# Reordered tail of the gate phase: spread of the last gather dots, and hand-over of the first value group on the vector and scalar engines

A Trainium2 kernel in raw Bass, reviewed for correctness before it was run.

## The reference

~~~python
import math
import jax
import jax.numpy as jnp
from jax import lax
import numpy as np
D_MODEL = 1024
BATCH = 1
SEQ = 512
DEPTH = 1
DEC_BATCH = 8
DEC_SEQ = 4
PAST_LEN = 256
PAGE_SIZE = 128
HEAD_DIM = 64
N_HEADS_FOX = 8
N_HEADS_DIL = 8
W_FOX = N_HEADS_FOX * HEAD_DIM
W_DIL = N_HEADS_DIL * HEAD_DIM
D_MIX = W_FOX + W_DIL
N_IN = 3 * W_FOX + 3 * W_DIL + N_HEADS_FOX
DIL_CONFIGS = ((128, 1), (512, 4), (2048, 16))
MAX_WINDOW = 2048
Q_BLOCK = 128
N_BUCKETS = 32
MAX_DISTANCE = 2048
N_KEYS = 128
N_EXPERTS = N_KEYS * N_KEYS
PEER_HEADS = 8
PEER_TOPK = 16
D_QUERY = 256
PEER_BLOCK = 256
RMS_EPS = 1e-6
FORGET_BIAS_INIT = 3.0
kernel_name = "hymba_fox_dilated_peer_step"
def rmsnorm(x, g):
    x32 = x.astype(jnp.float32)
    y = x32 * lax.rsqrt(jnp.mean(x32 * x32, axis=-1, keepdims=True) + RMS_EPS)
    return (y * g.astype(jnp.float32)).astype(x.dtype)
def t5_bucket(dist):
    exact = N_BUCKETS // 2
    d32 = jnp.maximum(dist, 1).astype(jnp.float32)
    large = exact + (jnp.log(d32 / exact) / math.log(MAX_DISTANCE / exact) * (N_BUCKETS - exact)).astype(jnp.int32)
    return jnp.where(dist < exact, dist, jnp.minimum(large, N_BUCKETS - 1))
def dilation_bias(rel_bias, window, dil):
    span = window // dil
    dist = jnp.arange(span + 1, dtype=jnp.int32) * dil
    return rel_bias[t5_bucket(dist)].astype(jnp.float32)
def split_projection(xn, w_in, b_f):
    z = xn @ w_in
    lead = z.shape[:-1]
    cuts = [W_FOX, 2 * W_FOX, 3 * W_FOX, 3 * W_FOX + W_DIL, 3 * W_FOX + 2 * W_DIL, 3 * W_FOX + 3 * W_DIL]
    qa, ka, va, qb, kb, vb, fz = jnp.split(z, cuts, axis=-1)
    fox = lambda t: t.reshape(*lead, N_HEADS_FOX, HEAD_DIM)
    dil = lambda t: t.reshape(*lead, N_HEADS_DIL, HEAD_DIM)
    logf = jax.nn.log_sigmoid(fz.astype(jnp.float32) + b_f.astype(jnp.float32))
    return fox(qa), fox(ka), fox(va), dil(qb), dil(kb), dil(vb), logf
def fox_prompt(q, k, v, logf):
    b, s, h, dh = q.shape
    nb = s // Q_BLOCK
    scale = dh ** -0.5
    k32 = k.astype(jnp.float32)
    v32 = v.astype(jnp.float32)
    cum_t = jnp.cumsum(logf, axis=1).transpose(0, 2, 1)
    q_blocks = q.reshape(b, nb, Q_BLOCK, h, dh).transpose(1, 0, 2, 3, 4)
    c_blocks = cum_t.reshape(b, h, nb, Q_BLOCK).transpose(2, 0, 1, 3)
    k_pos = jnp.arange(s)
    def block(args):
        qi, ci, bi = args
        sc = jnp.einsum("bqhd,bkhd->bhqk", qi.astype(jnp.float32), k32) * scale
        sc = sc + ci[..., :, None] - cum_t[:, :, None, :]
        q_pos = bi * Q_BLOCK + jnp.arange(Q_BLOCK)
        sc = jnp.where(k_pos[None, :] <= q_pos[:, None], sc, -jnp.inf)
        p = jax.nn.softmax(sc, axis=-1)
        return jnp.einsum("bhqk,bkhd->bqhd", p, v32)
    o = lax.map(block, (q_blocks, c_blocks, jnp.arange(nb)))
    return o.transpose(1, 0, 2, 3, 4).reshape(b, s, h, dh)
def fox_sample(q, k_new, v_new, logf_new, k_past, v_past, logf_past):
    past = k_past.shape[1]
    n_new = q.shape[1]
    scale = q.shape[-1] ** -0.5
    q32 = q.astype(jnp.float32)
    cum = jnp.cumsum(jnp.concatenate([logf_past.astype(jnp.float32), logf_new], axis=1), axis=1).transpose(0, 2, 1)
    sc = jnp.concatenate([
        jnp.einsum("bqhd,bkhd->bhqk", q32, k_past.astype(jnp.float32)),
        jnp.einsum("bqhd,bkhd->bhqk", q32, k_new.astype(jnp.float32))], axis=-1) * scale
    sc = sc + cum[:, :, past:, None] - cum[:, :, None, :]
    q_pos = past + jnp.arange(n_new)
    k_pos = jnp.arange(past + n_new)
    sc = jnp.where(k_pos[None, :] <= q_pos[:, None], sc, -jnp.inf)
    p = jax.nn.softmax(sc, axis=-1)
    return (jnp.einsum("bhqk,bkhd->bqhd", p[..., :past], v_past.astype(jnp.float32))
            + jnp.einsum("bhqk,bkhd->bqhd", p[..., past:], v_new.astype(jnp.float32)))
def dilated_prompt_branch(q, k, v, bias, window, dil):
    b, s, h, dh = q.shape
    span = window // dil
    n = s // dil
    nb = -(-n // Q_BLOCK)
    n_pad = nb * Q_BLOCK
    def residue(t):
        return t.reshape(b, n, dil, h, dh).transpose(0, 2, 1, 3, 4)
    qr = jnp.pad(residue(q), ((0, 0), (0, 0), (0, n_pad - n), (0, 0), (0, 0)))
    qr = qr.reshape(b, dil, nb, Q_BLOCK, h, dh).astype(jnp.float32)
    def key_windows(t):
        tr = jnp.pad(residue(t), ((0, 0), (0, 0), (Q_BLOCK, n_pad - n), (0, 0), (0, 0)))
        tr = tr.reshape(b, dil, nb + 1, Q_BLOCK, h, dh)
        return jnp.concatenate([tr[:, :, :-1], tr[:, :, 1:]], axis=3).astype(jnp.float32)
    kw = key_windows(k)
    vw = key_windows(v)
    sc = jnp.einsum("brcqhd,brckhd->brchqk", qr, kw) * dh ** -0.5
    i = jnp.arange(Q_BLOCK)[:, None]
    j = jnp.arange(2 * Q_BLOCK)[None, :]
    dist = Q_BLOCK + i - j
    band = (dist >= 0) & (dist <= span)
    real = (jnp.arange(nb)[:, None, None] >= 1) | (j >= Q_BLOCK)[None]
    mask = band[None] & real
    sc = sc + bias[jnp.clip(dist, 0, span)].transpose(2, 0, 1)
    sc = jnp.where(mask[:, None], sc, -jnp.inf)
    m = jnp.max(sc, axis=-1, keepdims=True)
    p = jnp.exp(sc - m)
    den = jnp.sum(p, axis=-1)
    o = jnp.einsum("brchqk,brckhd->brcqhd", p / den[..., None], vw)
    lse = (m[..., 0] + jnp.log(den)).transpose(0, 1, 2, 4, 3)
    o = o.reshape(b, dil, n_pad, h, dh)[:, :, :n].transpose(0, 2, 1, 3, 4).reshape(b, s, h, dh)
    lse = lse.reshape(b, dil, n_pad, h)[:, :, :n].transpose(0, 2, 1, 3).reshape(b, s, h)
    return o, lse
def combine_dilations(outs, lses):
    w = jax.nn.softmax(jnp.stack(lses, axis=0), axis=0)
    return jnp.sum(w[..., None] * jnp.stack(outs, axis=0), axis=0)
def dilated_prompt(q, k, v, rel_bias):
    outs, lses = [], []
    for window, dil in DIL_CONFIGS:
        o, l = dilated_prompt_branch(q, k, v, dilation_bias(rel_bias, window, dil), window, dil)
        outs.append(o)
        lses.append(l)
    return combine_dilations(outs, lses)
def dilated_sample(q, k_ext, v_ext, n_buf, rel_bias):
    n_new = q.shape[1]
    dh = q.shape[-1]
    q32 = q.astype(jnp.float32)
    outs, lses = [], []
    for window, dil in DIL_CONFIGS:
        span = window // dil
        idx = n_buf + jnp.arange(n_new)[:, None] - jnp.arange(span + 1)[None, :] * dil
        valid = idx >= 0
        idx = jnp.maximum(idx, 0)
        kg = jnp.take(k_ext, idx, axis=1).astype(jnp.float32)
        vg = jnp.take(v_ext, idx, axis=1).astype(jnp.float32)
        sc = jnp.einsum("bqhd,bqjhd->bhqj", q32, kg) * dh ** -0.5
        sc = sc + dilation_bias(rel_bias, window, dil).T[:, None, :]
        sc = jnp.where(valid, sc, -jnp.inf)
        m = jnp.max(sc, axis=-1, keepdims=True)
        p = jnp.exp(sc - m)
        den = jnp.sum(p, axis=-1)
        outs.append(jnp.einsum("bhqj,bqjhd->bqhd", p / den[..., None], vg))
        lses.append((m[..., 0] + jnp.log(den)).transpose(0, 2, 1))
    return combine_dilations(outs, lses)
def merge_heads(o_fox, o_dil, g_fox, g_dil, w_out, dtype):
    lead = o_fox.shape[:-2]
    y = jnp.concatenate([rmsnorm(o_fox.reshape(*lead, W_FOX), g_fox),
                         rmsnorm(o_dil.reshape(*lead, W_DIL), g_dil)], axis=-1)
    return (y.astype(dtype) @ w_out).astype(dtype)
def peer(xn, w_query, sub_keys, u_tab, v_tab):
    lead = xn.shape[:-1]
    x2 = xn.reshape(-1, D_MODEL)
    t = x2.shape[0]
    nblk = -(-t // PEER_BLOCK)
    xb = jnp.pad(x2, ((0, nblk * PEER_BLOCK - t), (0, 0))).reshape(nblk, PEER_BLOCK, D_MODEL)
    half = D_QUERY // 2
    k1 = sub_keys[0].astype(jnp.float32)
    k2 = sub_keys[1].astype(jnp.float32)
    def block(xt):
        q = (xt @ w_query).astype(jnp.float32).reshape(PEER_BLOCK, PEER_HEADS, D_QUERY)
        s1 = jnp.einsum("thc,nc->thn", q[..., :half], k1)
        s2 = jnp.einsum("thc,nc->thn", q[..., half:], k2)
        v1, i1 = lax.top_k(s1, PEER_TOPK)
        v2, i2 = lax.top_k(s2, PEER_TOPK)
        cand = (v1[..., :, None] + v2[..., None, :]).reshape(PEER_BLOCK, PEER_HEADS, PEER_TOPK * PEER_TOPK)
        cidx = (i1[..., :, None] * N_KEYS + i2[..., None, :]).reshape(PEER_BLOCK, PEER_HEADS, PEER_TOPK * PEER_TOPK)
        top, pos = lax.top_k(cand, PEER_TOPK)
        eidx = jnp.take_along_axis(cidx, pos, axis=-1)
        g = jax.nn.softmax(top, axis=-1)
        hid = jnp.einsum("thkd,td->thk", u_tab[eidx].astype(jnp.float32), xt.astype(jnp.float32))
        a = g * jax.nn.gelu(hid, approximate=False)
        return jnp.einsum("thk,thkd->td", a, v_tab[eidx].astype(jnp.float32))
    out = lax.map(block, xb).reshape(nblk * PEER_BLOCK, D_MODEL)[:t]
    return out.reshape(*lead, D_MODEL).astype(xn.dtype)
def setup_inputs(seed: int = 0) -> dict:
    key = jax.random.key(seed)
    ks = jax.random.split(key, 24)
    f32 = jnp.float32
    n_pages = PAST_LEN // PAGE_SIZE
    n_used = DEC_BATCH * n_pages
    n_pool = n_used + max(1, n_used // 4)
    win_buf = min(MAX_WINDOW, PAST_LEN)
    def nrm(k, shape, scale):
        return jax.random.normal(k, shape, f32) * scale
    return {
        "x_prompt": nrm(ks[0], (BATCH, SEQ, D_MODEL), 1.0),
        "x_sample": nrm(ks[1], (DEC_BATCH, DEC_SEQ, D_MODEL), 1.0),
        "cache_k_fox": nrm(ks[2], (DEPTH, n_pool, PAGE_SIZE, N_HEADS_FOX, HEAD_DIM), 1.0),
        "cache_v_fox": nrm(ks[3], (DEPTH, n_pool, PAGE_SIZE, N_HEADS_FOX, HEAD_DIM), 1.0),
        "cache_logf_fox": jax.nn.log_sigmoid(FORGET_BIAS_INIT + nrm(ks[4], (DEPTH, n_pool, PAGE_SIZE, N_HEADS_FOX), 1.0)),
        "cache_k_win": nrm(ks[5], (DEPTH, DEC_BATCH, win_buf, N_HEADS_DIL, HEAD_DIM), 1.0),
        "cache_v_win": nrm(ks[6], (DEPTH, DEC_BATCH, win_buf, N_HEADS_DIL, HEAD_DIM), 1.0),
        "page_table": jax.random.permutation(ks[7], n_pool)[:n_used].reshape(DEC_BATCH, n_pages).astype(jnp.int32),
        "g_attn": 1.0 + nrm(ks[8], (DEPTH, D_MODEL), 0.02),
        "w_in": nrm(ks[9], (DEPTH, D_MODEL, N_IN), D_MODEL ** -0.5),
        "b_fgate": FORGET_BIAS_INIT + nrm(ks[10], (DEPTH, N_HEADS_FOX), 0.1),
        "g_out_fox": 1.0 + nrm(ks[11], (DEPTH, W_FOX), 0.02),
        "g_out_dil": 1.0 + nrm(ks[12], (DEPTH, W_DIL), 0.02),
        "w_out": nrm(ks[13], (DEPTH, D_MIX, D_MODEL), D_MIX ** -0.5),
        "rel_bias": nrm(ks[14], (N_BUCKETS, N_HEADS_DIL), 0.5),
        "g_ffn": 1.0 + nrm(ks[15], (DEPTH, D_MODEL), 0.02),
        "w_query": nrm(ks[16], (DEPTH, D_MODEL, PEER_HEADS * D_QUERY), D_MODEL ** -0.5),
        "sub_keys": nrm(ks[17], (DEPTH, 2, N_KEYS, D_QUERY // 2), (D_QUERY // 2) ** -0.5),
        "u_experts": nrm(ks[18], (DEPTH, N_EXPERTS, D_MODEL), D_MODEL ** -0.5),
        "v_experts": nrm(ks[19], (DEPTH, N_EXPERTS, D_MODEL), (PEER_HEADS * PEER_TOPK) ** -0.5),
        "g_final": 1.0 + nrm(ks[20], (D_MODEL,), 0.02),
    }
def reference(x_prompt, x_sample, cache_k_fox, cache_v_fox, cache_logf_fox, cache_k_win, cache_v_win,
              page_table, g_attn, w_in, b_fgate, g_out_fox, g_out_dil, w_out, rel_bias, g_ffn,
              w_query, sub_keys, u_experts, v_experts, g_final):
    hp = x_prompt
    hs = x_sample
    n_dec = x_sample.shape[0]
    win_prompt = min(MAX_WINDOW, x_prompt.shape[1])
    n_buf = cache_k_win.shape[2]
    kfp, vfp, lfp, kfs, vfs, lfs, kwp, vwp, kws, vws = [], [], [], [], [], [], [], [], [], []
    for l in range(DEPTH):
        qa, ka, va, qb, kb, vb, lf = split_projection(rmsnorm(hp, g_attn[l]), w_in[l], b_fgate[l])
        o_fox = fox_prompt(qa, ka, va, lf)
        o_dil = dilated_prompt(qb, kb, vb, rel_bias)
        hp = hp + merge_heads(o_fox, o_dil, g_out_fox[l], g_out_dil[l], w_out[l], hp.dtype)
        hp = hp + peer(rmsnorm(hp, g_ffn[l]), w_query[l], sub_keys[l], u_experts[l], v_experts[l])
        kfp.append(ka)
        vfp.append(va)
        lfp.append(lf)
        kwp.append(kb[:, -win_prompt:])
        vwp.append(vb[:, -win_prompt:])
        qa, ka, va, qb, kb, vb, lf = split_projection(rmsnorm(hs, g_attn[l]), w_in[l], b_fgate[l])
        k_past = cache_k_fox[l][page_table].reshape(n_dec, -1, N_HEADS_FOX, HEAD_DIM)
        v_past = cache_v_fox[l][page_table].reshape(n_dec, -1, N_HEADS_FOX, HEAD_DIM)
        lf_past = cache_logf_fox[l][page_table].reshape(n_dec, -1, N_HEADS_FOX)
        o_fox = fox_sample(qa, ka, va, lf, k_past, v_past, lf_past)
        o_dil = dilated_sample(qb, jnp.concatenate([cache_k_win[l], kb], axis=1),
                               jnp.concatenate([cache_v_win[l], vb], axis=1), n_buf, rel_bias)
        hs = hs + merge_heads(o_fox, o_dil, g_out_fox[l], g_out_dil[l], w_out[l], hs.dtype)
        hs = hs + peer(rmsnorm(hs, g_ffn[l]), w_query[l], sub_keys[l], u_experts[l], v_experts[l])
        kfs.append(ka)
        vfs.append(va)
        lfs.append(lf)
        kws.append(kb)
        vws.append(vb)
    y_prompt = rmsnorm(hp, g_final)
    y_sample = rmsnorm(hs, g_final)
    return (y_prompt, y_sample,
            jnp.stack(kfp), jnp.stack(vfp), jnp.stack(lfp),
            jnp.stack(kfs), jnp.stack(vfs), jnp.stack(lfs),
            jnp.stack(kwp), jnp.stack(vwp),
            jnp.stack(kws), jnp.stack(vws))
_drawn_inputs = setup_inputs
def setup_inputs(seed=0):
    import zlib
    import numpy as np
    out = dict(_drawn_inputs(seed))
    spreads = {}
    factors = {'g_out_fox': 16.925, 'g_out_dil': 17.678, 'g_ffn': 30.288, 'g_final': 8.715}
    for name, (base, spread) in spreads.items():
        noise = np.random.default_rng([zlib.crc32(name.encode()), seed]).standard_normal(out[name].shape)
        drawn = base * np.exp(spread * noise) if base else spread * noise
        out[name] = jnp.asarray(drawn.astype(out[name].dtype))
    for name, factor in factors.items():
        out[name] = (out[name] * factor).astype(out[name].dtype)
    return out
~~~

## The kernel before

This version passed the check below.

Parts that the change does not touch are left out, as marked.

~~~python
import math
import numpy as np
import concourse.bass as bass
from concourse import mybir
from contextlib import ExitStack
F32 = mybir.dt.float32
F32R = mybir.dt.float32r
U32 = mybir.dt.uint32
BF16 = mybir.dt.bfloat16
ACT = mybir.ActivationFunctionType
ALU = mybir.AluOpType
AX = mybir.AxisListType
P = 128
D = 1024
KD = D // P
SEQ, DEC_B, DEC_S, PAST = 512, 8, 4, 256
PAGE = 128
NS = DEC_B * DEC_S
NT = SEQ + NS
TT = SEQ // P + 1
NTP = TT * P
HALF = NT // 2
HD, NH = 64, 8
PAIRS = NH
NBK = 32
NEG = -1.0e30
EPS = 1e-6
NK = 128
TOPK = 16
DIST = SEQ + P
SCALE8 = HD ** 0.5
TD = SEQ - P
TDT = TD // P
CH = 32
NCH = TD // CH
GT = 4
NG = NK // GT
NSLOT = NH * TOPK
SG = P // NS
SR = NSLOT // SG
ROW = SG + 1
def rows(t):
    return P if t < TT - 1 else NS
def build(nc, A, O):
    ctx = ExitStack()
    persistent = ExitStack()
    def sem(name):
        return ctx.enter_context(nc.semaphore(name))
    def sb(stack, name, shape, dt=F32, side="left"):
        return stack.enter_context(nc.sbuf_tensor(name, shape, dt, side=side))
    def ps(stack, name, shape):
        return stack.enter_context(nc.psum_tensor(name, shape, F32))
    bias_dram = nc.dram_tensor("bias_rows", (2 * NH, DIST), F32, kind="Internal").ap()
    turned_dram = nc.dram_tensor("turned_bias_rows", (NH, DIST), F32, kind="Internal").ap()
    tile_dram = nc.dram_tensor("bias_tiles", (2, NH, P, SEQ), F32, kind="Internal").ap()
    cum_dram = nc.dram_tensor("cum_rows", (NH, SEQ), F32, kind="Internal").ap()
    logf_dram = nc.dram_tensor("logf_rows", (NH, NT), F32, kind="Internal").ap()
    gate_dram = nc.dram_tensor("gate_matrix", (NCH, P, NK, CH), F32, kind="Internal").ap()
    gelu_dram = nc.dram_tensor("hidden_values", (NK, P, TD), F32, kind="Internal").ap()
    with ctx:
# ... lines 61 to 73 left out
        def brief(name):
            brief_sems.append(nc.alloc_semaphore(name=name))
            return brief_sems[-1]
        def late_sem(name):
            late_sems.append(nc.alloc_semaphore(name=name))
# ... lines 79 to 81 left out
        NORM_SEMS = ("cleared", "squared", "meaned", "rooted", "inverted", "rowed", "turned", "split_hi", "split_lo", "chain")
        def pipelined_norm(sems, source, row_of, slot_tiles, gain, stat, root, rtmp, sq, tp, hi, lo):
            cleared, squared, meaned, rooted, inverted, rowed, turned, split_hi, split_lo, chain = sems
            GROUPS = ((0, 3), (3, TT))
            HALVES = 2 * TT
# ... lines 87 to 172 left out
        def token_rows_product(st, tag, xhi, xlo, w, wld, w_dram, w_tiles, evacuate, acc):
            CW = 256
# ... lines 175 to 504 left out
        NPG = PAST // PAGE
        GB = 4
        UC = PAST + NS
# ... lines 508 to 515 left out
        T = sb(paged, "T", [P, 4, UC])
# ... lines 517 to 533 left out
        with ExitStack() as st:
            QB = TT - 1
            at = [sum(SEQ - i * P for i in range(b)) for b in range(QB + 1)]
            ET = sb(st, "ET", [P, 2, at[QB]])
# ... lines 538 to 547 left out
            S = [ps(st, f"S{i}", [P, SEQ]) for i in range(4)]
            ST = [ps(st, f"ST{i}", [P, SEQ]) for i in range(2)]
            OT = ps(st, "OT", [P, SEQ])
            DN = ps(st, "DN", [P, SEQ])
# ... lines 552 to 556 left out
            FOX = PAIRS // 2
# ... lines 558 to 562 left out
            def attend_on_gpsimd(pool):
# ... lines 564 to 568 left out
                for b in range(DEC_B):
                    g, bi = b // GB, b % GB
                    for i in range(NPG):
                        page = pool.value_load(pt[0:1, b * NPG + i:b * NPG + i + 1], min_val=0, max_val=n_pool - 1)
                        pool.dma_start(kc[:, b, :, i * PAGE:(i + 1) * PAGE], A["k_pages"][page]).then_inc(kld[g], 16)
                        pool.dma_start(vc[:, b, i], A["v_pages"][page]).then_inc(vld[g], 16)
                        src = A["logf_pages"][page].unsqueeze(1).broadcast_to([NH, DEC_S, PAGE])
                        pool.dma_start(lg[NS * bi:NS * (bi + 1), g, i * PAGE:(i + 1) * PAGE], src).then_inc(sam["lg"], 16)
# ... lines 577 to 692 left out
            def attend_on_vector(dve):
                nc.vector.memset(ones[:], 1.0).then_inc(ones_set, 1)
                def maxima(j, i):
                    n = (i + 1) * P
                    for u in range(2):
# ... lines 698 to 701 left out
                        nc.vector.tensor_tensor_reduce(
                            out=S[i % 2 * 2 + u][:, :n], in0=S[i % 2 * 2 + u][:, :n], in1=bias, scale=-1.0, scalar=3.0e38,
                            op0=ALU.add, op1=ALU.min, accum_out=negm[:, j % 2, u, i:i + 1]).then_inc(max_done, 1)
                def diagonals(j):
                    if j >= FOX:
# ... lines 707 to 834 left out
        with ExitStack() as st:
# ... lines 836 to 842 left out
            L = sb(st, "sL", [P, 2, UC])
            E = sb(st, "sE", [P, 2, UC])
            ET = sb(st, "sET", [P, 2, NPG + 1, P])
# ... lines 846 to 849 left out
            S = [ps(st, f"sS{i}", [P, UC]) for i in range(2)]
            TP = [ps(st, f"sTP{i}", [P, NPG + 1, P]) for i in range(2)]
            OP = [ps(st, f"sOP{i}", [P, 512]) for i in range(2)]
            OS = [ps(st, f"sOS{i}", [NS, 512]) for i in range(2)]
# ... lines 854 to 876 left out
            def _(dve):
# ... lines 878 to 897 left out
                def logits(i):
# ... lines 899 to 903 left out
                    nc.vector.tensor_tensor_reduce(
                        out=L[:, i % 2], in0=S[i % 2][:], in1=T[:, i], scale=-1.0 / SCALE8, scalar=3.0e38,
                        op0=ALU.add, op1=ALU.min, accum_out=negm[:, i:i + 1]).then_inc(s["l"], 1)
                logits(0)
                for i in range(4):
# ... lines 909 to 947 left out
            def _(pe):
# ... lines 949 to 974 left out
                for i, (kind, g) in enumerate(units):
# ... lines 976 to 990 left out
                    for bi in range(GB):
                        b = GB * g + bi
                        pe.wait_ge((vld, vwin)[kind][g], 16 * GB * (NPG, 1)[kind])
                        for j in range(NPG):
                            last = nc.tensor.matmul(OP[i % 2][NS * bi:NS * (bi + 1), :], ET[:, i % 2, j, NS * bi:NS * (bi + 1)],
# ... lines 996 to 1010 left out
        LOOK = ROW + GT
# ... lines 1012 to 1023 left out
        UR = 4
# ... lines 1025 to 1034 left out
        GG = sb(pick, "GG", [P, TT, P])
# ... lines 1036 to 1045 left out
        with ExitStack() as st:
            CW = 256
            CHUNKS = D // CW
# ... lines 1049 to 1058 left out
            hi_done, lo_done, mm_done, half_out, out_done, gain_ld, m_mean, m_root, m_chain, m_inv, q_split = (
                late_sem("po_" + n) for n in ("hi", "lo", "mm", "half", "out", "gain", "m_mean", "m_root", "m_chain", "m_inv", "q_split"))
            f_sems = [late_sem("f_" + n) for n in NORM_SEMS]
            block = st.enter_context(nc.Block())
# ... lines 1063 to 1181 left out
            pool.wait_ge(u_hi, m + 1)
            nc.gpsimd.tensor_tensor(ulo[:, i], uw[:, r], uhi[:, i].bitcast(F32), ALU.subtract).then_inc(u_lo, 1)
        def hidden_product(pe, m, i, parts=(0, 1)):
            if 0 in parts:
                pe.wait_ge(u_lo, m + 3)
                pe.wait_ge(gelu_done, m + 1)
            for k in range(parts[0] * KD // 2, (parts[-1] + 1) * KD // 2):
                last = mm3(hp[i][:, :TD], uhi[:, i, k], ulo[:, i, k], x2hi[:, k, P:SEQ], x2lo[:, k, P:SEQ],
                           k == 0, k == KD - 1)
            if 1 in parts:
                last.then_inc(h_mm, 1)
        def store_hidden(sp, m, i):
            sp.wait_ge(gelu_done, m + 3)
            sp.dma_start(gelu_dram[m], ge[:, i]).then_inc(ge_stored[i], 16)
        def hidden_gelu(act, m, i, store=True):
            act.wait_ge(h_mm, m + 3)
            act.wait_ge(ge_stored[i], (m - i) * 8 + 16)
            nc.scalar.activation(ge[:, i], hp[i][:, :TD], ACT.Gelu).then_inc(gelu_done, 1)
            if not store:
                return
            act.wait_ge(gelu_done, m + 3)
            act.dma_start(gelu_dram[m], ge[:, i]).then_inc(ge_stored[i], 16)
        RT = 4
        QX, GX = 16, 8
        MIX = QX - 3
        NI = NCH // 2
        GTI = (NK - RT * NH - QX - GX) // NI
        G0 = RT * NH + QX
        assert G0 + GTI * NI + GX == NK and GTI % 2 == 0 and QX % 2 == 0 and GX % 2 == 0 and RT % 2 == 0
        table_prep = sem("table_prep")
        table_spread = sem("table_spread")
        TK = TT * TOPK
        far = ExitStack()
        gb = sb(far, "gathered", [P, ROW, D], side="right")
        buffers = [gb[:, b] for b in range(ROW)] + [vw[:, i] for i in range(GT)]
        gathered = [sem(f"gathered{b}") for b in range(LOOK)]
        FIRST_DOTS = ROW
        TURN_ROWS = (ROW, ROW - 1)
        PAIR_ROWS = sum(TURN_ROWS)
        IN_TURNS = ((NI // 2 - 1) * PAIR_ROWS + 2 * ROW) * ROW
        LAST_DOTS = SR * ROW - FIRST_DOTS - IN_TURNS
        TAIL = FIRST_DOTS + IN_TURNS
        assert PAIR_ROWS == LOOK and 0 < LAST_DOTS <= 3 * (GX - 3)
        names = ("tr", "trev", "cut", "oh", "dist", "first", "mm", "ev", "part", "x2p", "tab", "idx", "dot", "hrow", "act")
        gs = {n: sem("g_" + n) for n in names}
        u_table, v_table = A["u_rows"], A["v_experts"].rearrange("n p d -> (n p) d")
        def request(pool, n, pairs=0):
            row, b = divmod(n, ROW)
            if n == 0:
                pool.wait_ge(gs["tab"], 1)
            if n == SG:
                pool.wait_ge(gs["idx"], LOOK)
            if row and b == 0:
                pool.wait_ge(gs["idx"], row + 1 + PAIR_ROWS * pairs)
            if n >= LOOK:
                pool.wait_ge(gs["dot"], n - LOOK + 1 + PAIR_ROWS * ROW * pairs)
            fetch(pool, n % LOOK, row % LOOK, b)
        def fetch(pool, to, slot, b):
            settle(pool)
            nc.gpsimd.indirect_dma_start(buffers[to], None, u_table,
                                         bass.IndirectOffsetOnAxis(ap=idx_row[:, slot, b:b + 1], axis=0)).then_inc(gathered[to], 16)
        def last_fetch(pool, t):
            row, b = divmod(TAIL + t, ROW)
            if b == 0:
                pool.wait_ge(gs["idx"], row + 1)
            to = tail_buffer(t)
            users = [n for n in range(TAIL) if n % LOOK == to] + [TAIL + q for q in range(t % ROW, t, ROW)]
            pool.wait_ge(gs["dot"], users[-1] + 1)
            fetch(pool, to, row % LOOK, b)
        def tail_buffer(t):
            free = sorted(range(ROW), key=lambda c: max(n for n in range(TAIL) if n % LOOK == c))
            return free[t % ROW]
        def multiply(dve, to, b, out):
            nc.vector.tensor_tensor_reduce(out=buffers[to], in0=buffers[to], in1=x2p[:, b // SG], scale=1.0, scalar=0.0,
                                           op0=ALU.mult, op1=ALU.add, accum_out=out).then_inc(gs["dot"], 1)
        with ExitStack() as st:
            w = w_q
            whi, wlo = q_hi, q_lo
            qT = sb(st, "qT", [P, 2, NT])
            sc = sb(st, "sc", [P, 2, TT, NK])
            sc2 = sb(st, "sc2", [P, 2, TT, NK])
            V8 = sb(st, "V8", [P, 2, TT, TOPK])
            X8 = sb(st, "X8", [P, 2, TT, TOPK], U32)
            XF = sb(st, "XF", [P, 2, TOPK, TT], BF16)
            HK = TOPK // 2
            NC = HK * TOPK + HK
# ... lines 1268 to 1286 left out
            wld = w_q_loaded
            names = ("hi", "lo", "mm", "ev", "smm", "sev", "read", "topk", "exin", "ex", "sum", "chain", "clr")
            qs = {n: sem("q_" + n) for n in names}
            qs["c"] = keys_loaded
            def route_on_sync(sp):
                sp.dma_start(iota[:], A["iota"]).then_inc(qs["c"], 16)
                assert RT % UR == 0 and QX % UR == 0
                for g in range(1, SG):
                    sp.dma_start(x2r[NS * g:NS * (g + 1), 1], x2r[:NS, 1]).then_inc(x2r_spread, 16)
# ... lines 1296 to 1305 left out
                for g in range(SG):
                    cols = slice(g * SR, (g + 1) * SR)
                    sp.dma_start(spread_idx[NS * g:NS * (g + 1), :, 0], sample_idx[:, cols]).then_inc(table_spread, 16)
                sp.wait_ge(table_prep, 3)
                for g in range(SG):
                    cols = slice(g * SR, (g + 1) * SR)
                    sp.dma_start(spread_gate[NS * g:NS * (g + 1), :, 0], GG[:NS, TT - 1, cols]).then_inc(table_spread, 16)
                for e in range(MIX + UR, QX + UR):
# ... lines 1314 to 1339 left out
            def route_on_scalar(act):
# ... lines 1341 to 1346 left out
                def split(n, u, j):
                    act.wait_ge(wld[u], 16 * j + 16)
                    act.wait_ge(qs["mm"], n + 1)
                    nc.scalar.activation(whi[:, u], w[:, u], ACT.Copy).then_inc(qs["hi"], 1)
                def turn(j, last):
                    for u in range(2):
                        n = 2 * j + u
                        act.wait_ge(qs["mm"], n + 3)
                        act.wait_ge(qs["smm"], n + 1)
                        nc.scalar.activation(qT[:, u].rearrange("p (a b) -> p a b", a=2), zp[:, :, :HALF],
# ... lines 1357 to 1388 left out
            def route_on_tensor(pe):
# ... lines 1390 to 1392 left out
                with pe.Fori(0, NH) as j:
                    for u in range(2):
# ... lines 1395 to 1397 left out
                        for k in range(KD):
                            for f in range(2):
                                last = mm3(zp[:, f, :HALF], whi[:, u, k], wlo[:, u, k],
                                           x2hi[:, k, f * HALF:(f + 1) * HALF], x2lo[:, k, f * HALF:(f + 1) * HALF],
                                           k == 0, k == KD - 1)
                        last.then_inc(qs["mm"], 1)
                        hidden_product(pe, RT * j + u, u)
                        pe.wait_ge(qs["ev"], n + 2)
# ... lines 1406 to 1425 left out
            def route_on_vector(dve):
# ... lines 1427 to 1431 left out
                LINKS = 18
# ... lines 1433 to 1509 left out
                dve.wait_ge(table_prep, 2)
                nc.vector.tensor_copy(idx_row[:, :, 0:SG], eidx[:, 0:LOOK, 0:SG]).then_inc(gs["tab"], 1)
                dve.wait_ge(table_spread, 16 * SG)
                nc.vector.tensor_copy(eidx[:, 0:SR, SG:], spread_idx[:]).then_inc(gs["tab"], 1)
                dve.wait_ge(gs["tab"], 2)
                nc.vector.tensor_copy(idx_row[:, :, SG:], eidx[:, 0:LOOK, SG:]).then_inc(gs["idx"], LOOK)
                dve.wait_ge(qs["ex"], 1)
                nc.vector.tensor_reduce(sm[:], heads, axis=AX.X, op=ALU.add).then_inc(qs["sum"], 1)
# ... lines 1518 to 1526 left out
        RING, AHEAD = 4, 2
# ... lines 1528 to 1536 left out
        alo = sb(value, "alo", [P, GT, TD], F32R)
        acc_s = sb(value, "acc_s", [P, 2 * RING * 4 * P - 2 * GT * TD])
        vhi = sb(value, "vhi", [P, GT, D], F32R)
        vlo = sb(value, "vlo", [P, GT, D], F32R)
# ... lines 1541 to 1543 left out
        gt = [x.rearrange("p (c i t) -> p c i t", c=NCH, i=GT)
              for x in (early_gates[1][:].rearrange("p i t -> p (i t)"), late_gates[1])]
        vld = [sem(f"x_vld{i}") for i in range(GT)]
        row_landed = [sem(f"x_row{b}") for b in range(ROW)]
        gld = [sem(f"x_gld{i}") for i in range(2)]
        names = ("a", "ahi", "alo", "vhi", "vlo", "vmm", "clear", "idx", "crow", "s0", "s1", "fetched", "init")
        xs = {n: sem("x_" + n) for n in names}
        BR = 4
# ... lines 1552 to 1555 left out
        def fetch_v_row(pool, r, slot, b):
            if b == 0:
                pool.wait_ge(xs["idx"], r + 1)
            pool.wait_ge(xs["fetched"], r * ROW + b + 1)
            settle(pool)
            nc.gpsimd.indirect_dma_start(gb[:, b], None, v_table,
                                         bass.IndirectOffsetOnAxis(ap=idx_row[:, slot, b:b + 1], axis=0)).then_inc(row_landed[b], 16)
        def weigh(dve, c, par):
            nc.vector.tensor_tensor(hd[par][:, c].rearrange("p (c t) -> p c t", c=NCH),
                                    hd[par][:, c].rearrange("p (c t) -> p c t", c=NCH), gt[par][:, :, c], ALU.mult).then_inc(xs["a"], 1)
        def round_v(act, c):
            nc.scalar.activation(vhi[:, c], vw[:, c], ACT.Copy).then_inc(xs["vhi"], 1)
        def rest_of_v(dve, m, c):
            dve.wait_ge(xs["vhi"], m + 1)
            nc.vector.tensor_tensor(vlo[:, c], vw[:, c], vhi[:, c].bitcast(F32), ALU.subtract).then_inc(xs["vlo"], 1)
        def round_a(act, m, c, par):
            act.wait_ge(xs["a"], m + 1)
            nc.scalar.activation(ahi[:, c], hd[par][:, c], ACT.Copy).then_inc(xs["ahi"], 1)
        def rest_of_a(dve, m, c, par):
            dve.wait_ge(xs["ahi"], m + 1)
            nc.vector.tensor_tensor(alo[:, c], hd[par][:, c], ahi[:, c].bitcast(F32), ALU.subtract).then_inc(xs["alo"], 1)
        stored = [sem(f"g_stored{u}") for u in range(2)]
        GR = CH // 4
        groups = [(u, r) for u in range(2) for r in range(GR)]
        N2 = 2 * GR
        assert G0 % UR == 0 and GTI * 2 % UR == 0 and GX % UR == 0 and NI % 2 == 0
        def over_turns(eng, turn):
            with eng.Fori(0, NI // 2 - 1) as pair:
                turn(pair, 0, False)
                turn(pair, 1, False)
            turn(NI // 2 - 1, 0, True)
            turn(NI // 2 - 1, 1, True)
        def slot(half, i):
            return (GTI * half + i) % UR
        def interleave(half_tile, group):
            at = 0
            for i in range(GTI):
                for part in range(2):
                    half_tile(i, part)
                    upto = N2 * (2 * i + part + 1) // (2 * GTI)
                    while at < upto:
                        group(at)
                        at += 1
        def gate_on_tensor(pe):
            pe.sem_inc(gs["mm"], RING)
            def turn(pair, half, last):
                j = 2 * pair + half
                def group(i):
                    pe.wait_ge(gs["oh"], j * N2 + i + 1)
                    if i % 2:
                        pe.wait_ge(gs["first"], j * N2 // 2 + i // 2 + 1 + GR // 2)
                    pe.wait_ge(gs["ev"], j * N2 + i + 1)
                    for k in range(4):
                        last = nc.tensor.matmul(gp[i % 2][:, k], oh[:, i % RING, k], og[:, i % RING, k], start=True, stop=True)
                    last.then_inc(gs["mm"], 1)
                interleave(lambda i, part: hidden_product(pe, G0 + GTI * j + i, i % 2, (part,)), group)
            over_turns(pe, turn)
            for e in range(GX):
                hidden_product(pe, NK - GX + e, e % 2)
        def gate_on_gpsimd(pool):
            pool.wait_ge(gs["trev"], 3)
# ... lines 1617 to 1638 left out
            over_turns(pool, turn)
            for t in range(LAST_DOTS):
                last_fetch(pool, t)
            for b in range(ROW):
                fetch_v_row(pool, 0, 0, b)
        def gate_on_vector(dve):
            dve.sem_inc(gs["part"], 2)
            dve.sem_inc(gs["ev"], 2)
            def build_one_hots(j, i):
                u, r = groups[i]
                if r == 0:
                    dve.wait_ge(gs["cut"], 2 * j + u + 1)
                dve.wait_ge(gs["mm"], j * N2 + i + 1)
                for k in range(4):
                    col = lambda q: chunkT[:, u, q, 4 * r + k:4 * r + k + 1]
                    if i % 2 == 0:
                        nc.vector.tensor_scalar(oh[:, i % RING, k], iota[:], col(1), None, ALU.is_equal)
                    last = nc.vector.tensor_scalar(og[:, i % RING, k], iota[:], col(0), col(2), ALU.is_equal, ALU.mult)
                last.then_inc(gs["oh"], 1)
                if r == GR - 1:
                    dve.wait_ge(gs["oh"], j * N2 + i + 1)
                    dve.sem_inc(gs["part"], 1)
            def dot(n, out, pair=0):
                row, b = divmod(n, ROW)
                dve.wait_ge(gathered[n % LOOK], 16 * (n // LOOK + 1) + 16 * ROW * pair)
                multiply(dve, n % LOOK, b, out)
                if b == ROW - 1:
                    later = row + LOOK + PAIR_ROWS * pair
                    nc.vector.tensor_copy(idx_row[:, row % LOOK], eidx[:, bass.ds(later, 1)].rearrange("p a b -> p (a b)")).then_inc(gs["idx"], 1)
            def keep(pair, half, n):
                done = FIRST_DOTS // ROW + half * ROW
                dve.wait_ge(gs["dot"], (done + n + PAIR_ROWS * pair) * ROW)
                nc.vector.tensor_copy(hid[:, bass.ds(done + PAIR_ROWS * pair, n)], hrow[:, :n]).then_inc(gs["hrow"], 1)
                dve.wait_ge(gs["hrow"], 2 * pair + half + 1)
            def split_lo(m, i, r):
                dve.wait_ge(u_hi, m + 1)
                nc.vector.tensor_tensor(ulo[:, i], uw[:, r], uhi[:, i].bitcast(F32), ALU.subtract).then_inc(u_lo, 1)
            def turn(pair, half, last):
                j = 2 * pair + half
                rows_here = ROW if last else TURN_ROWS[half]
                at, built = 0, AHEAD
                for i in range(GTI):
                    while built < N2 * (i + 1) // GTI + AHEAD:
                        if built < N2:
                            build_one_hots(j, built)
                        elif not (last and half):
                            build_one_hots(j + 1, built - N2)
                        built += 1
                    split_lo(G0 + GTI * j + i + 2, i % 2, slot(half, i + 2))
                    while at < rows_here * ROW * (i + 1) // GTI:
                        q, b = divmod(at, ROW)
                        dot(FIRST_DOTS + half * ROW * ROW + at, hrow[:, q, b:b + 1], pair)
                        at += 1
                keep(pair, half, rows_here)
            dve.wait_ge(gs["x2p"], 2)
            dve.wait_ge(u_lo, G0 + 3)
            split_lo(G0 + 1, 1, 1)
            for i in range(AHEAD):
                build_one_hots(0, i)
            for n in range(FIRST_DOTS):
                dot(n, hid[:, n // ROW, n % ROW:n % ROW + 1])
            over_turns(dve, turn)
            for e in range(GX - 2):
                split_lo(NK - GX + e + 2, e % 2, (e + 2) % UR)
                for t in range(3 * e, min(3 * e + 3, LAST_DOTS)):
                    row, b = divmod(TAIL + t, ROW)
                    to = tail_buffer(t)
                    landings = len([n for n in range(TAIL) if n % LOOK == to]) + t // ROW + 1
                    dve.wait_ge(gathered[to], 16 * landings)
                    multiply(dve, to, b, hid[:, row, b:b + 1])
                if e == GX - 4:
                    dve.wait_ge(gs["dot"], SR * ROW)
                    nc.vector.tensor_copy(idx_row[:, 0:BR], eidx[:, 0:BR]).then_inc(xs["idx"], BR)
                    dve.sem_inc(xs["fetched"], ROW)
                    dve.wait_ge(stored[1], 16 * (NI + 1))
                    for c in range(GT):
                        rest_of_v(dve, c, c)
            dve.wait_ge(gs["act"], 1)
            nc.vector.tensor_tensor(coef[:], hid[:], sgate[:], ALU.mult)
            dve.wait_ge(gld[0], 32)
            for c in range(GT):
                weigh(dve, c, 0)
            for c in range(GT):
                rest_of_a(dve, c, c, 0)
        def gate_on_scalar(act):
            act.sem_inc(stored[0], 16)
            act.sem_inc(stored[1], 16)
            act.sem_inc(gs["first"], GR // 2)
            u_split_hi(act, G0 + 1, 1, 1)
            def first_one_hot(j, i):
                u, r = groups[i]
                act.wait_ge(gs["cut"], 2 * j + u + 1)
                act.wait_ge(gs["mm"], j * N2 + i + 1)
                for k in range(4):
                    last = nc.scalar.activation(oh[:, i % RING, k], iota[:], ACT.Abs, scale=-1.0,
                                                bias=chunkT[:, u, 1, 4 * r + k:4 * r + k + 1])
                last.then_inc(gs["dist"], 1)
                act.wait_ge(gs["dist"], j * (N2 // 2) + i // 2 + 1)
                nc.scalar.activation(oh[:, i % RING], oh[:, i % RING], ACT.Relu, scale=-1.0, bias=1.0).then_inc(gs["first"], 1)
            first_one_hot(0, 1)
            def turn(pair, half, last):
                j = 2 * pair + half
                def tile(i, part):
                    m = G0 + GTI * j + i
                    if part == 1:
                        hidden_gelu(act, m, i % 2, False)
                        u_split_hi(act, m + 2, i % 2, slot(half, i + 2))
                def store(j, u):
                    act.wait_ge(gs["ev"], j * N2 + (u + 1) * GR + 2)
                    act.dma_start(gate_dram[2 * j + u], gst[:, u]).then_inc(stored[u], 16)
                def group(i):
                    u, r = groups[i]
                    if r == 1 and u == 1:
                        store(j, 0)
                    if r == 0:
                        act.wait_ge(stored[u], 16 * j + 16)
                    act.wait_ge(gs["mm"], j * N2 + i + RING + 1)
                    nc.scalar.activation(gst[:, u, :, 4 * r:4 * r + 4].rearrange("p i t -> p t i"), gp[i % 2][:],
                                         ACT.Copy).then_inc(gs["ev"], 1)
                    if i % 2 and i + 2 < N2:
                        first_one_hot(j, i + 2)
                    elif i % 2 and not (last and half):
                        first_one_hot(j + 1, i + 2 - N2)
                interleave(tile, group)
                store(j, 1)
            over_turns(act, turn)
            for e in range(GX):
                hidden_gelu(act, NK - GX + e, e % 2)
                if e < GX - 2:
                    u_split_hi(act, NK - GX + e + 2, e % 2, (e + 2) % UR)
                if 1 <= e <= GT:
                    act.wait_ge(stored[0], 16 * (NI + 1))
                    act.wait_ge(vld[e - 1], 16)
                    round_v(act, e - 1)
                if e == GX - 3:
                    act.wait_ge(gs["dot"], SR * ROW)
                    act.wait_ge(gs["hrow"], NI)
                    nc.scalar.activation(hid[:], hid[:], ACT.Gelu).then_inc(gs["act"], 1)
                if e == GX - 2:
                    act.wait_ge(gs["mm"], NI * N2 + RING)
                    for c in range(GT):
                        round_a(act, c, c, 0)
        def gate_on_sync(sp):
            def turn(pair, half, last):
                j = 2 * pair + half
                for i in range(GTI):
                    u_fetch(sp, G0 + GTI * j + i + UR, slot(half, i))
                    if i:
                        store_hidden(sp, G0 + GTI * j + i - 1, (i - 1) % 2)
                store_hidden(sp, G0 + GTI * j + GTI - 1, (GTI - 1) % 2)
            over_turns(sp, turn)
            for e in range(UR, GX):
                u_fetch(sp, NK - GX + e, e % UR)
                if e == UR + 1:
                    sp.wait_ge(gs["dot"], TAIL)
                    for i in range(GT):
                        sp.dma_start(vw[:, i], A["v_experts"][i]).then_inc(vld[i], 16)
            for u in range(2):
                sp.wait_ge(stored[u], 16 * (NI + 1))
            for i in range(2):
                sp.wait_ge(ge_stored[i], 8 * 2 * GT + 16)
            sp.wait_ge(gs["cut"], 2 * NI)
            load_gates(sp, 0, 0)
            for i in range(GT):
                sp.wait_ge(xs["vlo"], i + 1)
                sp.dma_start(vw[:, i], A["v_experts"][GT + i]).then_inc(vld[i], 16)
            sp.wait_ge(u_lo, NK + 2)
            load_gates(sp, 1, 1)
        gate.close()
        hidden.close()
        with ExitStack() as st:
            va = {t: ps(st, f"va{t}", [P, 2, SEQ]) for t in (1, 0, 2)}
            acc0 = ps(st, "acc0", [P, D])
            BT = 16
            NB = NK // BT
            assert BR * NB == SR
            def over_bodies(eng, step):
                step(0, True, False)
                with eng.Fori(0, NB - 2) as j:
                    step(j + 1, False, False)
                step(NB - 1, False, True)
            ns = {n: sem("n_" + n) for n in ("ld", "set", "tile", "sample", "first", "sum", "sq", "mean", "root", "inv", "y", "chain", "out", "gain", "y0")}
            ssq, root, rtmp = (sb(st, "f" + n, [P, TT]) for n in ("ssq", "root", "rtmp"))
            gf = sb(st, "fgain", [P, D])
            sq = sb(st, "fsq", [P, D])
            steps = ((0, TT - 2), (TT - 2, TT - 1), (TT - 1, TT))
            def sum_samples(pe):
                pe.wait_ge(x2r_spread, 16 * SG)
                pe.wait_ge(ns["first"], 1)
                pe.wait_ge(xs["s1"], SR + 1)
                for f in range(2):
                    ins = nc.tensor.matmul(acc0[:NS, f * SEQ:(f + 1) * SEQ], slot_sum[:], acc_s[:, f * SEQ:(f + 1) * SEQ], start=True, stop=True)
# ... lines 1831 to 1864 left out
            def final_on_scalar(act):
# ... lines 1866 to 1870 left out
                def square_root(g):
                    a, b = steps[g]
                    act.wait_ge(ns["mean"], g + 1)
                    nc.scalar.activation(root[:, a:b], ssq[:, a:b], ACT.Sqrt).then_inc(ns["root"], 1)
                act.wait_ge(xs["s0"], SR * SG + 1)
                nc.scalar.activation(h[:, 0], acc0[:], ACT.Copy).then_inc(ns["first"], 1)
                act.wait_ge(ns["set"], 1)
# ... lines 1878 to 1897 left out
            def value_on_sync(sp):
                def body(b, first, last):
                    for q in range(BT // GT):
# ... lines 1901 to 1904 left out
                        if not (first and q < 2):
                            for i in range(GT):
                                sp.wait_ge(xs["vlo"], (g - 1) * GT + i + 1)
                                sp.dma_start(vw[:, i], A["v_experts"][g * GT + i]).then_inc(vld[i], 16)
                for i in range(2):
                    sp.wait_ge(ge_stored[i], 8 * NK + 16)
                sp.dma_start(gf[:], A["g_final"].broadcast_to([P, D])).then_inc(ns["ld"], 16)
                over_bodies(sp, body)
            def value_on_scalar(act):
                act.wait_ge(gs["dot"], SR * ROW)
                nc.scalar.activation(acc0[:], h[:, 0], ACT.Copy).then_inc(xs["init"], 1)
                def body(b, first, last):
                    for i in range(BT):
                        m = b * BT + i
                        c = i % GT
                        if first and i < GT:
                            continue
                        act.wait_ge(vld[c], 4 * (m - c) + 16)
                        act.wait_ge(xs["vmm"], m - GT + 1)
                        round_v(act, c)
                        round_a(act, m, c, i // GT % 2)
                over_bodies(act, body)
            def value_on_vector(dve):
# ... lines 1928 to 1932 left out
                def add_expert(b, n):
                    q, c = divmod(n, ROW)
                    r = b * BR + q
                    dve.wait_ge(row_landed[c], 16 * r + 16)
                    if c < SG:
# ... lines 1938 to 1940 left out
                        dve.wait_ge(xs["s0"], r * SG + c + 2)
                        dve.sem_inc(xs["fetched"], 1)
                    else:
                        nc.vector.scalar_tensor_tensor(acc_s[:], gb[:, c], crow[:, q, c:c + 1], acc_s[:],
                                                       ALU.mult, ALU.add).then_inc(xs["s1"], 1)
                        dve.wait_ge(xs["s1"], r + 2)
                        dve.sem_inc(xs["fetched"], 1)
                        nc.vector.tensor_copy(idx_row[:, q:q + 1], eidx[:, bass.ds(r + BR, 1)]).then_inc(xs["idx"], 1)
                def body(b, first, last):
                    nc.vector.tensor_copy(crow[:], coef[:, bass.ds(b * BR, BR)]).then_inc(xs["crow"], 1)
                    dve.wait_ge(xs["crow"], b + 1)
                    at = 0
# ... lines 1953 to 1968 left out
            def value_on_gpsimd(pool):
                pool.wait_ge(gs["mm"], NI * N2 + RING)
                nc.gpsimd.memset(acc_s[:], 0.0).then_inc(xs["clear"], 1)
                def body(b, first, last):
# ... lines 1973 to 1980 left out
            def value_on_tensor(pe):
                def body(b, first, last):
                    for i in range(BT):
# ... lines 1984 to 1988 left out
                        for t in range(TDT):
                            cols = slice(t * P, (t + 1) * P)
                            if start and t == 0:
                                pe.wait_ge(gs["ev"], NI * N2 + 2)
                            if start and t == 1:
                                pe.wait_ge(gelu_done, NK + 2)
                            if start and t == 2:
                                pe.wait_ge(gs["dot"], SR * ROW)
                            for f in range(2):
                                out = va[t][:, f]
# ... lines 1999 to 2069 left out
def kernel(**inputs):
# ... lines 2071 to 2076 left out
    F = NH * HD
# ... lines 2078 to 2086 left out
    arrays = {
# ... lines 2088 to 2102 left out
        "slot_sum": np.tile(np.eye(NS, dtype=np.float32), (SG, 1)),
# ... lines 2104 to 2107 left out
        "iota": np.tile(np.arange(P, dtype=np.float32), (P, 1)),
# ... lines 2109 to 2115 left out
    A = {k[3:]: nc.dram_tensor(k, a.shape, mybir.dt.from_np(a.dtype), kind="ExternalInput").ap() for k, a in arrays.items()}
    O = {k: nc.dram_tensor("out_" + k, shape, F32, kind="ExternalOutput").ap() for k, shape in outs.items()}
# ... lines 2118 to 2127 left out
~~~

## The change

The change reshapes the end of the gate phase so that the last hidden tiles are not held up by work for the value phase. The 15 remaining dots follow a table, `TAIL_DOTS`, which puts few dots beside the early splits and most beside the last ones. Rounding of the first expert rows moves to later trips on the scalar engine. The first group's weighing, rests and rounding, the hidden Gelu and the coefficient product run after the loops, ordered so that the value phase's first matmuls get their operands before the coefficients are formed.

~~~diff
--- before.py
+++ after.py
@@ -1220,8 +1220,10 @@
         PAIR_ROWS = sum(TURN_ROWS)
         IN_TURNS = ((NI // 2 - 1) * PAIR_ROWS + 2 * ROW) * ROW
         LAST_DOTS = SR * ROW - FIRST_DOTS - IN_TURNS
         TAIL = FIRST_DOTS + IN_TURNS
+        TAIL_DOTS = (3, 4, 5, 7, 10, 15)
+        assert TAIL_DOTS[-1] == LAST_DOTS and len(TAIL_DOTS) == GX - 2
         assert PAIR_ROWS == LOOK and 0 < LAST_DOTS <= 3 * (GX - 3)
         names = ("tr", "trev", "cut", "oh", "dist", "first", "mm", "ev", "part", "x2p", "tab", "idx", "dot", "hrow", "act")
         gs = {n: sem("g_" + n) for n in names}
         u_table, v_table = A["u_rows"], A["v_experts"].rearrange("n p d -> (n p) d")
@@ -1697,30 +1699,30 @@
                 build_one_hots(0, i)
             for n in range(FIRST_DOTS):
                 dot(n, hid[:, n // ROW, n % ROW:n % ROW + 1])
             over_turns(dve, turn)
+            done = 0
             for e in range(GX - 2):
                 split_lo(NK - GX + e + 2, e % 2, (e + 2) % UR)
-                for t in range(3 * e, min(3 * e + 3, LAST_DOTS)):
+                upto = TAIL_DOTS[e]
+                for t in range(done, upto):
                     row, b = divmod(TAIL + t, ROW)
                     to = tail_buffer(t)
                     landings = len([n for n in range(TAIL) if n % LOOK == to]) + t // ROW + 1
                     dve.wait_ge(gathered[to], 16 * landings)
                     multiply(dve, to, b, hid[:, row, b:b + 1])
-                if e == GX - 4:
-                    dve.wait_ge(gs["dot"], SR * ROW)
-                    nc.vector.tensor_copy(idx_row[:, 0:BR], eidx[:, 0:BR]).then_inc(xs["idx"], BR)
-                    dve.sem_inc(xs["fetched"], ROW)
-                    dve.wait_ge(stored[1], 16 * (NI + 1))
-                    for c in range(GT):
-                        rest_of_v(dve, c, c)
-            dve.wait_ge(gs["act"], 1)
-            nc.vector.tensor_tensor(coef[:], hid[:], sgate[:], ALU.mult)
+                done = upto
+            dve.wait_ge(gs["dot"], SR * ROW)
+            nc.vector.tensor_copy(idx_row[:, 0:BR], eidx[:, 0:BR]).then_inc(xs["idx"], BR)
+            dve.sem_inc(xs["fetched"], ROW)
+            dve.wait_ge(stored[1], 16 * (NI + 1))
             dve.wait_ge(gld[0], 32)
             for c in range(GT):
                 weigh(dve, c, 0)
-            for c in range(GT):
+                rest_of_v(dve, c, c)
                 rest_of_a(dve, c, c, 0)
+            dve.wait_ge(gs["act"], 1)
+            nc.vector.tensor_tensor(coef[:], hid[:], sgate[:], ALU.mult)
         def gate_on_scalar(act):
             act.sem_inc(stored[0], 16)
             act.sem_inc(stored[1], 16)
             act.sem_inc(gs["first"], GR // 2)
@@ -1765,20 +1767,18 @@
             for e in range(GX):
                 hidden_gelu(act, NK - GX + e, e % 2)
                 if e < GX - 2:
                     u_split_hi(act, NK - GX + e + 2, e % 2, (e + 2) % UR)
-                if 1 <= e <= GT:
+                if 3 <= e < 3 + GT:
                     act.wait_ge(stored[0], 16 * (NI + 1))
-                    act.wait_ge(vld[e - 1], 16)
-                    round_v(act, e - 1)
-                if e == GX - 3:
-                    act.wait_ge(gs["dot"], SR * ROW)
-                    act.wait_ge(gs["hrow"], NI)
-                    nc.scalar.activation(hid[:], hid[:], ACT.Gelu).then_inc(gs["act"], 1)
-                if e == GX - 2:
-                    act.wait_ge(gs["mm"], NI * N2 + RING)
-                    for c in range(GT):
-                        round_a(act, c, c, 0)
+                    act.wait_ge(vld[e - 3], 16)
+                    round_v(act, e - 3)
+            act.wait_ge(gs["mm"], NI * N2 + RING)
+            for c in range(GT):
+                round_a(act, c, c, 0)
+            act.wait_ge(gs["dot"], SR * ROW)
+            act.wait_ge(gs["hrow"], NI)
+            nc.scalar.activation(hid[:], hid[:], ACT.Gelu).then_inc(gs["act"], 1)
         def gate_on_sync(sp):
             def turn(pair, half, last):
                 j = 2 * pair + half
                 for i in range(GTI):
~~~

## The check

The check is the build for the chip, then a run in the instruction-level simulator with its race detector on. The run must end, and the outputs must be finite and agree with the reference within bounds. The ways it can end:

A. it passes
B. a data race: two accesses to the same memory (SBUF, PSUM or DRAM) that nothing orders, a PSUM bank conflict among them
C. a semaphore race: a wait that different increments can meet, or an increment or clear that is not ordered with a wait and can change what the wait sees
D. deadlock or hang: instructions wait on each other for ever, whether the build finds the cycle, the simulator stops, or the run times out
E. NaN or inf turns up in an output or on the way
F. wrong values: finite, but they differ from the reference by more than the check allows
G. a read of memory that was never written or still holds another tile's data, or an access out of bounds
H. the build refuses the kernel: no space, an operand or instruction that the hardware rules do not allow, or a check of the builder such as low-precision accumulation
I. the chip stops the program with an error

## The review, before the run

**Constants.** NI = 6, GTI = 12, G0 = 48, ROW = 5, LOOK = 9, SR·ROW = 160. IN_TURNS = (2·9 + 10)·5 = 140, so TAIL = 145 and LAST_DOTS = 15. `TAIL_DOTS` has six entries ending in 15, so both new asserts hold and every t from 0 to 14 runs once, in order.

**Tail gathers.** `last_fetch` waits for the previous user of its buffer, and `landings` depends only on t. Regrouping the dots changes no count. Fetches wait only on earlier dots and earlier `idx_row` copies, so there is no cycle. The tail uses only the `gb` buffers, so the sync engine may reload `vw` after `gs["dot"]` reaches 145.

**u tiles.** DVE still issues `split_lo` for tiles 122 to 127 at e = 0 to 5. `u_lo` still reaches NK + 2. Safe.

**Scalar engine, e = 3 to 6.** `round_v` waits on `stored[0]` at 112 (16 + 6·16) and on `vld[e - 3]`. Sync issues those loads at its own e = 5, which needs only dot 145. No cycle.

**Deadlock over the hand-over.** DVE waits for `gld[0]`, which sync raises without `vlo`. DVE then does `weigh(0)`. ACT leaves its loop after tile 127, whose `u_lo` DVE already supplied, and answers with `round_a(0)`, and so on through c = 3. The Gelu needs dot 160 and `hrow` 6, both given earlier. DVE's wait on `gs["act"]` comes after everything ACT needs. No hang.

**Reused memory.** By their sizes, `ahi`, `alo` and `acc_s` appear to take the one-hot buffers' space. Their writes still follow `act.wait_ge(gs["mm"], NI * N2 + RING)`, directly or through `ahi`, and `acc_s` is cleared after the same count. `vlo` still follows `stored[1]`. `idx_row` and `gb` are reused only after dot 160. `hd[0]` is weighed after `gld[0]`, and `rest_of_a` follows `ahi`, so it also follows `weigh`.

**Semaphores.** `xs["a"]`, `vhi`, `vlo`, `ahi` and `alo` each still have one incrementing engine and the same totals. No wait has become ambiguous.

**Numerics.** The arithmetic and its operands are unchanged.

**Least trusted place: `coef`.** `nc.vector.tensor_tensor(coef[:], hid[:], sgate[:], ALU.mult)` carries no `then_inc`, before or after the change.

In the old order four `weigh` calls followed it, each raising `xs["a"]`. ACT answered through `xs["ahi"]`, and DVE waited for `ahi` at 4 inside `rest_of_a`. Completion of `weigh(3)` implies completion of the earlier `coef` write, so that round trip ordered it before any later DVE read.

In the new order `coef` is the last instruction of `gate_on_vector`. All four `weigh` and `rest_of_a` calls precede it, so their waits say nothing about it.

The next visible DVE access is in `value_on_vector`: `nc.vector.tensor_copy(crow[:], coef[:, bass.ds(b * BR, BR)])`. The wait on `xs["crow"]` comes after that read.

The start of `value_on_vector` is not shown, but a wait there on `init`, `clear`, `s0` or `alo` could not cover a write that raises nothing and has no incrementing DVE instruction shown between it and the read. Cross-phase waits such as `act.wait_ge(gs["dot"], SR * ROW)` at the start of the value phase suggest there is no barrier between the phases.

Program order on DVE is not enough. The Trainium skill's page "VectorE: DVE Perf Modes" reports that a read directly after a write on the same engine, with no semaphore, can return stale data. The kernel guards such pairs elsewhere: `crow` is followed by its own wait, `gs["tab"]` is waited at 2 before the table is copied, and `keep` waits on `gs["dot"]` before it copies `hrow`. So the detector most likely reports the write and read of `coef` as unordered. Only a hidden incremented DVE instruction with a wait, or a drain, would close this.

A 0.14, B 0.77, C 0.02, D 0.03, E 0.01, F 0.02, G 0.01, H 0.00, I 0.00

Forecast: B

## The result

The version failed with a data race.

~~~text
RaceCondition: Single-core race (core 0)
READ(coef) without proper synchronization with prior op WRITE(coef) which is DVE instruction #2226, but this READ is only synchronized with DVE instructions through #2223.
Prior Instruction I-13176 : DVE TensorTensor wait:S[g_act]>=1 out=[dt.float32@coef_set:[[160, 128], [1, 160]]] in=[dt.float32@hid_set:[[160, 128], [1, 160]], dt.float32@sgate_set:[[160, 128], [1, 160]]] op=AluOpType.mult 
Current Instruction I-13182 : DVE TensorCopy out=[dt.float32@crow_set:[[20, 128], [1, 20]]] in=[dt.float32@coef_set:[[160, 128], [1, 20]]]  update:S[x_crow]++1
~~~

## The repair

A later version passed the same check. Against the failing version:

~~~diff
--- before.py
+++ after.py
@@ -1711,23 +1711,24 @@
                     dve.wait_ge(gathered[to], 16 * landings)
                     multiply(dve, to, b, hid[:, row, b:b + 1])
                 done = upto
             dve.wait_ge(gs["dot"], SR * ROW)
             nc.vector.tensor_copy(idx_row[:, 0:BR], eidx[:, 0:BR]).then_inc(xs["idx"], BR)
             dve.sem_inc(xs["fetched"], ROW)
             dve.wait_ge(stored[1], 16 * (NI + 1))
             dve.wait_ge(gld[0], 32)
             for c in range(GT):
+                if c == GT - 1:
+                    dve.wait_ge(gs["act"], 1)
+                    nc.vector.tensor_tensor(coef[:], hid[:], sgate[:], ALU.mult)
                 weigh(dve, c, 0)
                 rest_of_v(dve, c, c)
                 rest_of_a(dve, c, c, 0)
-            dve.wait_ge(gs["act"], 1)
-            nc.vector.tensor_tensor(coef[:], hid[:], sgate[:], ALU.mult)
         def gate_on_scalar(act):
             act.sem_inc(stored[0], 16)
             act.sem_inc(stored[1], 16)
             act.sem_inc(gs["first"], GR // 2)
             u_split_hi(act, G0 + 1, 1, 1)
             def first_one_hot(j, i):
                 u, r = groups[i]
                 act.wait_ge(gs["cut"], 2 * j + u + 1)
                 act.wait_ge(gs["mm"], j * N2 + i + 1)
@@ -1767,23 +1768,24 @@
             for e in range(GX):
                 hidden_gelu(act, NK - GX + e, e % 2)
                 if e < GX - 2:
                     u_split_hi(act, NK - GX + e + 2, e % 2, (e + 2) % UR)
                 if 3 <= e < 3 + GT:
                     act.wait_ge(stored[0], 16 * (NI + 1))
                     act.wait_ge(vld[e - 3], 16)
                     round_v(act, e - 3)
             act.wait_ge(gs["mm"], NI * N2 + RING)
-            for c in range(GT):
+            for c in range(GT - 1):
                 round_a(act, c, c, 0)
             act.wait_ge(gs["dot"], SR * ROW)
             act.wait_ge(gs["hrow"], NI)
             nc.scalar.activation(hid[:], hid[:], ACT.Gelu).then_inc(gs["act"], 1)
+            round_a(act, GT - 1, GT - 1, 0)
         def gate_on_sync(sp):
             def turn(pair, half, last):
                 j = 2 * pair + half
                 for i in range(GTI):
                     u_fetch(sp, G0 + GTI * j + i + UR, slot(half, i))
                     if i:
                         store_hidden(sp, G0 + GTI * j + i - 1, (i - 1) % 2)
                 store_hidden(sp, G0 + GTI * j + GTI - 1, (GTI - 1) % 2)
             over_turns(sp, turn)
~~~

## Which parts matter

Each of these was run through the same check:

- only the part of the repair at lines 1720 to 1720 (from `weigh(dve, c, 0)`) of the failing version: deadlocked ("DeadlockException: Deadlock detected! / simulate(): machine quiescent with 12 timeline(s) still parked — deadlock: /   core 0 I-10879: parked on SemWait { wait: SyncWait { sync_type: semaphore, id: 223, ant_name: Some("x_vlo"), wait_mode: sem_ge_imm, wait_value: Some(4), wait_reg: None }, receive_overhead_ns: 12 }")
- only the part of the repair at lines 1723 to 1724 (from `dve.wait_ge(gs["act"], 1)`) of the failing version: read memory that it had not written, or went out of bounds ("RuntimeError: Attempt to read data for sbuf tensor coef (id: 87) accessed memory that's potentially conflicting with /   - qkT (line 50, ")
- only the part of the repair at lines 1776 to 1776 (from `for c in range(GT):`) of the failing version: deadlocked ("DeadlockException: Deadlock detected! / simulate(): machine quiescent with 44 timeline(s) still parked — deadlock: /   core 0 I-10878: parked on DeviceAcquire { device: Engine { engine: PE, component: WAIT_STAGE }, role: OTHER, parts: DeviceParts { mask: 65535, mode: 0 } }")
- only the part of the repair at lines 1781 to 1781 (from `def gate_on_sync(sp):`) of the failing version: failed with a data race ("RaceCondition: Single-core race (core 0) / WRITE(ahi) without proper synchronization with prior op WRITE(ahi) which is Activation instruction #957, but this WRITE is only synchronized with Activation instructions through #956. / Prior Instruction I-7759 : ACT Activation wait:S[x_a]>=4 out=[dt.float32r@ahi_set+1152:[[1536, 128], [1, 384]]] in=[dt.float32@hd_set+1152:[[1536, 128], [1, 384]], 0, 1, 0] func=ActivationFunctionType.Copy  update:S[x_ahi]++1")
- the repair without its part at lines 1720 to 1720 (from `weigh(dve, c, 0)`) of the failing version: read memory that it had not written, or went out of bounds ("RuntimeError: Attempt to read data for sbuf tensor coef (id: 87) accessed memory that's potentially conflicting with /   - qkT (line 50, ")
- the repair without its part at lines 1776 to 1776 (from `for c in range(GT):`) of the failing version: deadlocked ("DeadlockException: Deadlock detected! / simulate(): machine quiescent with 11 timeline(s) still parked — deadlock: /   core 0 I-10881: parked on SemWait { wait: SyncWait { sync_type: semaphore, id: 223, ant_name: Some("x_vlo"), wait_mode: sem_ge_imm, wait_value: Some(4), wait_reg: None }, receive_overhead_ns: 12 }")

## Why

**The fault.** The change makes the product `nc.vector.tensor_tensor(coef[:], hid[:], sgate[:], ALU.mult)` the last Vector instruction of `gate_on_vector`. It raises no semaphore. The reader is `nc.vector.tensor_copy(crow[:], coef[:, bass.ds(b * BR, BR)])` at the top of the value body. The tool prints that copy with no wait and with no offset into `coef`, which fits `step(0, True, False)`. Its own `dve.wait_ge(xs["crow"], b + 1)` comes after it.

**The numbers.** Counting back from the write, #2226, in code order gives `rest_of_a` for c = 3 (#2225), `rest_of_v` for c = 3 (#2224) and `weigh` for c = 3 (#2223). This takes waits as riding on the instructions, as the tool prints `wait:S[g_act]>=1`.

`weigh(3)` brings `xs["a"]` to 4. ACT's `round_a(3)` waits for that and brings `xs["ahi"]` to 4. `rest_of_a(3)` waits for `ahi` 4. The Vector engine's last proof about itself is therefore #2223, as the message says. The wait on `gs["act"]` adds nothing, because nothing that ACT waits for up to the Gelu is raised by a Vector instruction after `weigh(3)`.

Before the change the missing increment was harmless. The product preceded all four `weigh` calls, so the wait for `ahi` 4 covered it.

**The repair.** At c = 3 it puts the wait on `gs["act"]` and the product ahead of `weigh(3)`. `weigh(3)` now follows the product in one in-order queue, and its answer through `a` and `ahi` proves that the product is complete before any later read. This is a real ordering, not a silencing of the check.

The scalar lines are its companions. With `act` awaited before `weigh(3)`, the Gelu must precede `round_a(3)` on ACT.

**The runs of parts:**
- Insertion at 1720 alone: on DVE the wait on `act` precedes `weigh(3)`; on ACT `round_a(3)`, which needs `a` at 4, precedes the Gelu, which raises `act`. Each holds the other. The printed wait for `x_vlo` 4 fits PE, a victim: `rest_of_v(3)` is stuck further down the DVE queue.
- Repair without 1776: the same cycle, since the full ACT loop still runs `round_a(3)` before the Gelu.
- Deletion at 1723 to 1724 alone, and the repair without 1720: `coef` is never written, and its read is refused.
- 1776 alone: ACT has no `round_a(3)`, so `rest_of_a(3)` on DVE waits for an `ahi` of 4 that nothing ahead of it supplies. The printed PE line fits a victim.
- 1781 alone: `round_a(3)` is issued twice. The prior write in the message, at offset 1152 = 3 · 384, is the c = 3 one. The later write is not printed but is most plausibly the duplicate.

No part passes alone. The repair without 1723 to 1724, and without 1781, was not run. By the code, the first leaves a trailing unsignalled product and the second leaves no `round_a(3)`.

**Unrelated lines.** `TAIL_DOTS`, the shifted `round_v` trips and the merged `rest_of_v` stay in the passing version.

**Not settled.** An alternative that keeps the product last, giving it an increment and waiting for that before the `crow` copy, was not run. Nothing shown says whether the simulated values were wrong.

## On a chip

It could: the Trainium skill's page "VectorE: DVE Perf Modes" says program order does not make a same-engine read-after-write safe, and a stale `coef` would silently give wrong coefficients. Harm here is not established, since the page's stale tile read was of the writer's last columns while this copy reads the first 20 of 160, and one intervening Vector operation removes the effect there; whether one stands between the two here is not shown. No run on a chip is shown.

## The review in hindsight

The review was right in letter and cause. The deciding step was to ask what had ordered `coef` in the old code, although its write "carries no `then_inc`, before or after the change". It found the borrowed round trip, `weigh` through `xs["a"]`, `round_a`, and the wait for `ahi` at 4, and saw that in the new order those calls "precede it, so their waits say nothing about it".

It also placed the `xs["crow"]` wait after the read. It handled the left-out start of `value_on_vector` soundly: a wait there on `init`, `clear`, `s0` or `alo` could not cover a write that raises nothing and has no incrementing Vector instruction shown between it and the read, and it left open a hidden incremented Vector instruction with a wait, or a drain. The tool's "through #2223" is where that argument puts the last proof, at `weigh(3)`.

Its other closings, on deadlock and on counts, are contradicted by nothing in the runs.

## What to carry to other kernels

When instructions are reordered, look for writes that raise no semaphore and find which later instruction's increment and wait was covering them; moving such a write behind that instruction can remove the ordering it relied on. A reader on the same engine still needs such a proof, from a wait or an explicit drain, because program order is not enough for the race detector. When the write is moved back in front of a handshake, check whether its producer on the other engine stands behind that handshake; if it does, move it as well, or the two engines wait on each other, as in two of the partial repairs.
